# A change to a kernel

A Trainium2 kernel in Tile. Each change is traced through the code before it is run; then its result is given, and at the end why.

## The inputs

From the reference program:

~~~python
D_MODEL = 2048
BATCH = 1
SEQ = 512
DEPTH = 1
CTX_LEN = 256
GRID_W = 64
D_MIX = D_MODEL
S5_WIDTH = D_MIX // 2
S5_GROUP = 16
S5_GROUPS = S5_WIDTH // S5_GROUP
S5_STATE = 64
DN_WIDTH = D_MIX - S5_WIDTH
DN_HEAD_DIM = 128
DN_HEADS = DN_WIDTH // DN_HEAD_DIM
DN_CONV = 5
DN_CHUNK = 64
N_IN = S5_WIDTH + 4 * DN_WIDTH + 4 * DN_HEADS
N_EXPERTS = 16
EXPERT_FF = D_MODEL // 2
EC_CAPACITY_FACTOR = 2
DEEPNORM_ALPHA = (2 * DEPTH) ** 0.25
DEEPNORM_BETA = (8 * DEPTH) ** -0.25
LN_EPS = 1e-5
RMS_EPS = 1e-6
kernel_name = "hybrid_s5_gdn_ec_dit_trunk"
_first_inputs = setup_inputs
_narrow_inputs = setup_inputs
~~~

The reference program's inputs, by name, type and shape:

~~~text
x: float32 [1, 512, 2048]
c: float32 [1, 2048]
ctx: float32 [1, 256, 2048]
c_ctx: float32 [2048]
ada_w: float32 [1, 2048, 12288]
ada_b: float32 [1, 12288]
w_in: float32 [1, 2048, 5152]
w_out: float32 [1, 2048, 2048]
s5_lam_re: float32 [1, 2, 64, 64]
s5_lam_im: float32 [1, 2, 64, 64]
s5_log_step: float32 [1, 2, 64]
s5_b_re: float32 [1, 2, 64, 64, 16]
s5_b_im: float32 [1, 2, 64, 64, 16]
s5_c_re: float32 [1, 2, 64, 16, 64]
s5_c_im: float32 [1, 2, 64, 16, 64]
s5_d: float32 [1, 1024]
s5_glu_w: float32 [1, 1024, 1024]
s5_glu_b: float32 [1, 1024]
dn_conv_w: float32 [1, 5, 3072]
dn_a_log: float32 [1, 2, 8]
dn_dt_bias: float32 [1, 2, 8]
dn_norm_w: float32 [1, 128]
ln1_g: float32 [1, 2048]
ln1_b: float32 [1, 2048]
ln2_g: float32 [1, 2048]
ln2_b: float32 [1, 2048]
router_w: float32 [1, 2048, 16]
exp_w1: float32 [1, 16, 2048, 1024]
exp_w3: float32 [1, 16, 2048, 1024]
exp_w2: float32 [1, 16, 1024, 2048]
~~~

## The kernel

This version passes the check below. Parts that the changes do not touch are left out, as marked.

~~~python
import itertools, math
PR=[12, 12, 5, 10, 3]
from contextlib import ExitStack
import numpy as np
import concourse.bass as bass
import concourse.tile as tile
from concourse import mybir
from concourse.masks import make_identity
F32 = mybir.dt.float32
F32R = mybir.dt.float32r
I32 = mybir.dt.int32
AF = mybir.ActivationFunctionType
# ... lines 13 to 17 left out
D = 2048
# ... lines 19 to 22 left out
KT = D // 128
# ... lines 24 to 35 left out
def mp(K, shape=(128, 4, 128), tag="mp"):
    return K.ps.tile(list(shape), F32, name=tag, tag=tag, bufs=K.banks[tag])
def pp(K, n=512):
    t = K.ps.tile([128, 512], F32, name="pp", tag="pp", bufs=K.banks["pp"])
    return t[:, :n]
def rsqrt(K, pool, y, x, shape, tag="rs"):
# ... lines 42 to 51 left out
def exp_acc(K, pool, y, x, shape, tag="xa"):
# ... lines 53 to 77 left out
def constants(K):
    nc = K.nc
    cp = K.const
    K.ident = cp.tile([128, 128], F32, name="ident")
    make_identity(nc, K.ident)
    with K.tc.tile_pool(name="ctmp", bufs=1) as tp:
# ... lines 84 to 86 left out
        K.sel32 = cp.tile([128, 32], F32, name="sel32")
        nc.vector.tensor_scalar(K.sel32, i2, 0.0, None, op0=ALU.is_equal)
        K.sel16 = K.sel32[:, 0:16]
# ... lines 90 to 92 left out
        K.eye16 = cp.tile([128, 16], F32, name="eye16")
        nc.vector.tensor_scalar(K.eye16, i16, 0.0, None, op0=ALU.is_equal)
# ... lines 95 to 97 left out
        K.par = cp.tile([128, 2], F32, name="par")
        nc.vector.tensor_scalar(K.par[:, 0:1], t, 0.0, None, op0=ALU.is_equal)
        nc.vector.tensor_scalar(K.par[:, 1:2], t, 16.0, None, op0=ALU.is_equal)
        K.i16 = cp.tile([96, 16, 16], F32, name="i16")
        g = tp.tile([96, 16, 16], I32, name="tg")
        nc.gpsimd.iota(g, pattern=[[1, 16], [-1, 16]], base=0, channel_multiplier=0)
        nc.vector.tensor_scalar(K.i16, g, 0.0, None, op0=ALU.is_equal)
    K.half = cp.tile([128, 2], F32, name="half")
    nc.gpsimd.memset(K.half, 0.0)
    nc.gpsimd.memset(K.half[0:64, 0:1], 1.0)
    nc.gpsimd.memset(K.half[64:128, 1:2], 1.0)
# ... lines 109 to 115 left out
    K.cT = K.const.tile([128, KT, 32], F32, name="cT", tag="cT")
# ... lines 117 to 129 left out
    K.cols = K.const.tile([128, 128], F32, name="cols")
# ... lines 131 to 142 left out
    K.glub = K.const.tile([128, 8], F32, name="glub")
    nc.scalar.activation(K.glub, pc[:, 0:8], AF.Copy, scale=0.5)
    K.nw = K.const.tile([128, 1], F32, name="nw")
# ... lines 146 to 148 left out
    K.cw = K.const.tile([128, 5, 24], F32, name="cw")
# ... lines 150 to 152 left out
    K.gbias = K.const.tile([64, 1], F32, name="gbias")
    K.nega = K.const.tile([64, 1], F32, name="nega")
# ... lines 155 to 160 left out
    exp_acc(K, p0, K.nega, al, [64, 1], tag="na")
    nc.vector.tensor_scalar(K.nega, K.nega, -1.0, None, op0=MUL)
def ada_chunk(K, I, pool, c0, nk=8, bufs=2):
# ... lines 164 to 166 left out
    for k0 in range(0, KT, nk):
        aw = pool.tile([128, nk, 512], F32, name="aw", tag="aw", bufs=bufs)
        nc.sync.dma_start(aw, ap(src, c0 + k0 * 128 * 6 * D, [[6 * D, 128], [128 * 6 * D, nk], [1, 512]]))
# ... lines 170 to 181 left out
def ada_cols(K, I, pool, c0, dst, m, **kw):
# ... lines 183 to 188 left out
    yield from ()
def ada_vec(K, I, pool, c0, dst, m, nk, bufs):
# ... lines 191 to 193 left out
    for k0 in range(0, KT, nk):
        aw = pool.tile([128, nk, 512], F32, name="aw", tag="aw", bufs=bufs)
        nc.sync.dma_start(aw, ap(I["ada_w"], c0 + k0 * 128 * 6 * D, [[6 * D, 128], [128 * 6 * D, nk], [1, 512]]))
# ... lines 197 to 202 left out
        if AVY:
            yield
# ... lines 205 to 213 left out
def ada_pair(K, I, pool, c0, dst, n):
# ... lines 215 to 219 left out
    for k0 in range(0, KT, nk):
        aw = pool.tile([128, 512 * AWK[1]], F32, name="aw", bufs=AWB)[:, 0:2 * w * nk].rearrange("p (k s c) -> p k s c", k=nk, s=2)
        for s in range(2):
            nc.sync.dma_start(aw[:, :, s], ap(src, (1 - s) * D + c0 + k0 * 128 * 6 * D, [[6 * D, 128], [128 * 6 * D, nk], [1, w]]))
# ... lines 224 to 233 left out
def phase_in(K, I, accp, keep):
# ... lines 235 to 239 left out
    with K.tc.tile_pool(name="p0", bufs=1) as p0:
# ... lines 241 to 246 left out
        def columns(xt, k0, n, load):
            c0 = 128 * (k0 % 4)
            if load:
                for b in range(4):
                    nc.sync.dma_start(xt[:, b, c0:c0 + load], ap(I["x"], 16 * b * D + 128 * k0, [[D, 16], [64 * D, 8], [1, load]]))
                nc.sync.dma_start(xt[:, 4:6, c0:c0 + load], ap(I["ctx"], 128 * k0, [[D, 128], [128 * D, 2], [1, load]]))
# ... lines 253 to 263 left out
        for k0, n in steps:
# ... lines 265 to 309 left out
def split_w(K, src, off, pitch, nk, M=128, pool=None):
# ... lines 311 to 325 left out
def proj_steps(K, I, c0, ctx, S):
    S.pl = pp(K)
    S.pc = pp(K, NC) if ctx else None
    for k0 in range(0, KT, K.wk):
# ... lines 330 to 335 left out
        yield
def proj(K, I, c0, ctx):
    S = Ctx()
# ... lines 339 to 341 left out
def proj_store(K, I, which, h):
    nc = K.nc
    ctx = which in (1, 2)
    S = Ctx()
    yield from proj_steps(K, I, 1024 + 1024 * which + 128 * h, ctx, S)
# ... lines 347 to 375 left out
    K.tm = K.gtp.tile([128, 6, 128], F32, name="tm")
# ... lines 377 to 398 left out
        V.tensor_scalar(q, q, K.nega, None, op0=MUL)
# ... lines 400 to 407 left out
    K.neg = K.gtp.tile([128, 6, 64], F32, name="neg")
# ... lines 409 to 424 left out
    K.ZW = []
    for i in range(2):
        K.ZW.append((K.dn.tile([128, 12, 128], F32, name=f"zw{i}"), K.dn.tile([128, 6, 64], F32, name=f"xt{i}")))
    K.M32 = K.dn.tile([128, 12, 32], F32, name="m32")
# ... lines 429 to 434 left out
def dn_front(K, h, S):
# ... lines 436 to 442 left out
    yield
    gc = [tm[:, :, 32 * d + h] for d in range(2)]
    be = [tm[:, :, 64 + 32 * d + h] for d in range(2)]
    S.kd = dn.tile([128, 2, 6], F32, name="kd", bufs=3)
    S.gl = dn.tile([128, 2, 6], F32, name="gl", bufs=3)
    dts = []
    for d in range(2):
# ... lines 450 to 459 left out
        G.affine_select(dt, dt, pattern=[[0, 6], [1, 128]], compare_op=ALU.is_ge, fill=-1e30, base=0, channel_multiplier=-1)
# ... lines 461 to 464 left out
    yield
    ss = dn.tile([128, 10], F32, name="ss")
    S.rn = rn = dn.tile([128, 10], F32, name="rn", bufs=3)
    S.kn = kn = dn.tile([128, 6, 128], F32, name="kn", bufs=3)
    for a, n in HALVES:
# ... lines 470 to 475 left out
        yield
    S.qT = qT = dn.tile([128, NL], F32, name="qT", bufs=2)
    conv_silu(K, h, [(rawq[:, :NL], 0, NL)], qT, rawq, V)
    yield
# ... lines 480 to 487 left out
    yield
    S.kT = kT = dn.tile([128, NT], F32, name="kT", bufs=1)
    for a, n in HALVES:
# ... lines 491 to 494 left out
        yield
    S.U = U = dn.tile([128, 12, 128], F32, name="U", bufs=2)
    for a, n in HALVES:
# ... lines 498 to 506 left out
        yield
    us = K.us[h % 2]
    nc.sync.dma_start(ap(us, 0, [[128, 128], [UP, 12], [1, 128]]), U)
    S.Ub = dn.tile([96, 16, 16], F32, name="Ub", tag="dO", bufs=2)
    nc.sync.dma_start(S.Ub, ap(us, 0, [[UP // 8, 96], [128, 16], [1, 16]]))
    S.qk = qk = dn.tile([128, 2, 4, 128], F32, name="qk", bufs=2)
    dq = qk[:, 1]
    G.tensor_tensor(dq, gb[:, 0:4], bc(gc[1][:, 0:4][:, :, None], [128, 4, 128]), op=SUB)
    G.affine_select(dq, dq, pattern=[[0, 4], [-1, 128]], compare_op=ALU.is_ge, fill=-1e30, base=0, channel_multiplier=1)
# ... lines 516 to 522 left out
    yield
def dn_values(K, h, S):
# ... lines 525 to 532 left out
    yield
    S.qd = []
# ... lines 535 to 538 left out
    yield
    S.vt = vt = dn.tile([128, 6, 128], F32, name="vt", bufs=2)
    for a, n in HALVES:
# ... lines 542 to 545 left out
        yield
def dn_inverse(K, h, S):
# ... lines 548 to 556 left out
    for m in range(15, 0, -1):
# ... lines 558 to 560 left out
        if m % 5 == 0:
            yield
# ... lines 563 to 568 left out
    for pr in range(2):
# ... lines 570 to 579 left out
    yield
# ... lines 581 to 584 left out
    yield
# ... lines 586 to 597 left out
    yield
# ... lines 599 to 606 left out
    yield
# ... lines 608 to 626 left out
    yield
# ... lines 628 to 635 left out
    yield
# ... lines 637 to 643 left out
    yield
def dn_scan(K, h, S):
# ... lines 646 to 652 left out
    S.po = po = mp(K, tag="po")
# ... lines 654 to 667 left out
    yield
    first = True
    for i in range(6):
        for d in range(2):
# ... lines 672 to 694 left out
            yield
    yield from dn_finish(K, h, S)
def dn_finish(K, h, S):
# ... lines 698 to 707 left out
    yield
# ... lines 709 to 718 left out
    rsqrt(K, dn, f, so, [128, 4], tag="ro")
    V.tensor_tensor(f, f, sc, op=MUL)
    on = S.qk[:, 0]
# ... lines 722 to 725 left out
    S.zs = zs
    if h + 8 < PARTS[-1][0]:
        nc.sync.dma_start(K.dnd[h], zs)
    yield
def chain(*gens):
    for g in gens:
        yield from g
def merge(*parts):
    live = [[g, n, 0] for g, n in parts]
    while live:
        e = min(live, key=lambda x: x[2] / x[1])
        e[2] += 1
        try:
            next(e[0])
# ... lines 740 to 911 left out
def s5_lags(K, sp, bt, pO, bb, cT):
# ... lines 913 to 919 left out
    for i in range(2):
# ... lines 921 to 923 left out
        for d in range(2):
            A.activation(Bz[:, :, :, :, d], b4, AF.Copy, scale=K.half[:, 1 - d:2 - d])
# ... lines 926 to 946 left out
    K.ds5 = sp.tile([128, 16], F32, name="ds5")
# ... lines 948 to 952 left out
        pr = bc(pw[:, :, 0, g:g + 4].rearrange("p j g -> p g j")[:, :, :, None], sh)
# ... lines 954 to 961 left out
def s5_states(K, sp, VT):
# ... lines 963 to 965 left out
    for q in range(32):
# ... lines 967 to 991 left out
        yield
# ... lines 993 to 1024 left out
        py = mp(K, (128, 4, 64))
# ... lines 1026 to 1040 left out
    K.nc.gpsimd.tensor_tensor(lo, src, hi.bitcast(F32), op=SUB)
# ... lines 1042 to 1066 left out
def s5_glu(K, I, pool):
# ... lines 1068 to 1076 left out
    yield
    for m in range(8):
        pz = pp(K)
        for k0 in range(0, 8, 4):
# ... lines 1081 to 1090 left out
        yield
def mix_tiles(K, I, k0, n, hi, lo):
    c = max(1, 4 // n)
    for m0 in range(0, KT, c):
        wh, wl = split_w(K, I["w_out"], 128 * m0 + k0 * 128 * D, D, n, M=128 * c)
        for j in range(c):
# ... lines 1097 to 1100 left out
            yield m0 + j, pz
def mix_parts(K, I, gp, parts):
    nc = K.nc
    V, A = nc.vector, nc.scalar
    for k0, n in parts:
# ... lines 1106 to 1109 left out
        for m, pz in mix_tiles(K, I, k0, n, hi, lo):
# ... lines 1111 to 1119 left out
            yield
def ada_rest(K, I):
    nc = K.nc
    cols = [K.const.tile([128, KT, 1], F32, name=f"ada{s}") for s in range(2, 6)]
    K.g1, K.sh2, K.sc2, K.g2 = cols
    for s, dst in zip(range(2, 6), cols):
        for ch in range(4):
            f = ada_vec if 4 * (s - 2) + ch in AV else ada_cols
            yield from f(K, I, K.ada, s * D + ch * 512, dst[:, 4 * ch:4 * ch + 4], 1, nk=K.nka[0], bufs=K.nka[1])
            yield
    nc.vector.tensor_scalar(K.sc2, K.sc2, 1.0, None, op0=ADD)
    yield
# ... lines 1132 to 1135 left out
    K.A = K.const.tile([128, KT], F32, name="colA")
    K.B = K.const.tile([128, KT], F32, name="colB")
# ... lines 1138 to 1140 left out
    K.wr_ = pool.tile([128, KT, 32], F32, name="wrt")
    r = K.const.tile([128, 512], F32, name="rt", tag="cT")
    K.sW, K.aff, K.slot = (r[:, o:o + n * NE].rearrange("p (a e) -> p a e", e=NE) for o, n in ((0, 2), (32, 4), (96, 4)))
    K.iota64 = r[:, 160:224]
# ... lines 1145 to 1163 left out
    K.ln2 = r[:, 224:256].rearrange("p (a k) -> p a k", a=2)
# ... lines 1165 to 1188 left out
    K.mv = p3.tile([128, 4, 2], F32, name="mv")
# ... lines 1190 to 1192 left out
    K.rstd = p3.tile([128, 4], F32, name="rstd")
# ... lines 1194 to 1212 left out
    V.tensor_tensor(l, pl, l, op=SUB)
    V.tensor_tensor(l, l, bc(K.rstd[:, :, None], sh), op=MUL)
    V.tensor_tensor(l, l, bc(K.sW[:, 1:2, :], sh), op=ADD)
    mx = p3.tile([128, 4], F32, name="lmx")
    V.tensor_reduce(mx, l, axis=AX.X, op=ALU.max)
    V.tensor_tensor(l, l, bc(mx[:, :, None], sh), op=SUB)
    e = p3.tile(sh, F32, name="lex")
    exp_acc(K, p3, e, l, sh)
    V.tensor_reduce(mx, e, axis=AX.X, op=ADD)
    V.reciprocal(mx, mx)
    V.tensor_tensor(K.aff, e, bc(mx[:, :, None], sh), op=MUL)
    pt = mp(K, (NE, 4, 128))
    for b in range(4):
        T.transpose(pt[:, b], K.aff[:, b], K.ident)
    w = p3.tile([NE, NL], F32, name="wk", tag="yT", bufs=3)
    V.tensor_copy(w.rearrange("e (r w) -> e w r", r=8), pt.rearrange("e b (w r) -> e (b w) r", r=8))
    m8 = p3.tile([NE, 8], F32, name="m8", bufs=2)
    for i in range(8):
        V.max(out=m8, in_=w)
        V.match_replace(out=w, in_to_replace=m8, in_values=w, imm_value=-1.0)
    s = p3.tile([NE, NL], F32, name="sl", tag="yT", bufs=3)
    c = p3.tile([NE, NL], F32, name="cu", tag="yT", bufs=3)
    sl = p3.tile([NE, NL], F32, name="slt", tag="yT", bufs=3)
    one = p3.tile([NE, 1], F32, name="one16")
    nc.gpsimd.memset(one, 1.0)
    V.tensor_scalar(s, w, 0.0, None, op0=ALU.is_lt)
    V.tensor_tensor_scan(c, bc(one, [NE, NL]), s, 0.0, op0=MUL, op1=ADD)
    V.tensor_tensor(c, c, s, op=MUL)
    V.tensor_scalar(sl.rearrange("e (w r) -> e r w", r=8), c.rearrange("e (r w) -> e r w", r=8), -1.0, None, op0=ADD)
    pt = mp(K, (128, 4, NE))
    for b in range(4):
        T.transpose(pt[:, b], sl[:, 128 * b:128 * b + 128], K.ident[:NE, :NE])
    V.tensor_copy(K.slot, pt)
def gather(K, pr, ep, S):
    nc = K.nc
    V, A, T = nc.vector, nc.scalar, nc.tensor
    oh = ep.tile([128, 4, 2, 64], F32, name="oh")
    for a in range(2):
        V.tensor_tensor(oh[:, :, a], bc(K.iota64[:, None, :], [128, 4, 64]), bc(K.slot[:, :, 2 * pr + a:2 * pr + a + 1], [128, 4, 64]), op=ALU.is_equal)
    S.oh = ohf = oh.rearrange("p b a s -> p b (a s)")
    S.selT = ep.tile([128, KT, 128], F32, name="selT")
    for q in range(4):
        pg = pp(K).rearrange("p (a b) -> p a b", a=4)
        for j in range(4):
            k = 4 * q + j
            for b in range(4):
                T.matmul(pg[:, j], K.y[:, k, b], ohf[:, b], start=(b == 0), stop=(b == 3))
        for j in range(4):
            k = 4 * q + j
            A.activation(S.selT[:, k], pg[:, j], AF.Identity, scale=K.A[:, k:k + 1], bias=K.B[:, k:k + 1])
        yield
def load(K, shape, src, gate=None, n=None):
    if gate is None and K.pre:
        return K.pre.pop(0)
    i, K.nw_ = K.nw_, K.nw_ + 1
    if 0 <= i - K.nws < NWX:
        t = K.wy.tile(shape, F32, name=f"wy{i}")
    else:
        t = K.ws.tile(shape, F32, name="ws", tag="ws", bufs=K.nws)
    if gate is not None:
        K.nc.gpsimd.tensor_copy(t[:, 0, 0:1], gate)
    t = t[:, :n]
    K.nc.sync.dma_start(t, src)
    return t
def load_in(K, I, pr, k0, w, a, gate=None):
    return load(K, [128, 2, FF], ap(I[("exp_w1", "exp_w3")[w]], (2 * pr + a) * D * FF + k0 * 128 * FF, [[FF, 128], [128 * FF, 2], [1, FF]]), gate)
def begin(K, I, gates):
    n = len(K.pre)
    for i, g in enumerate(gates, n):
        K.pre.append(load_in(K, I, 0, 2 * (i // 4), i // 2 % 2, i % 2, g))
def slots(K, pr, S):
    V, A, T = K.nc.vector, K.nc.scalar, K.nc.tensor
    S.G = K.ep2.tile([128, NL], F32R, name="G")
    pg = pp(K)
    for b in range(4):
        T.transpose(pg[:, 128 * b:128 * b + 128], S.oh[:, b], K.ident)
    A.copy(S.G, pg)
    pg = pp(K, 2)
    for b in range(4):
        T.matmul(pg, S.oh[:, b], K.aff[:, b, 2 * pr:2 * pr + 2], start=(b == 0), stop=(b == 3))
# ... lines 1293 to 1299 stand in the diff
        ws = {}
        for w in range(2):
# ... lines 1302 to 1307 stand in the diff
                    for a in range(2):
                        T.matmul(acc4[2 * w + c][64 * a:64 * a + 64], S.selT[:, k, 64 * a:64 * a + 64], ws[w, a][:, kk, 512 * c:512 * c + 512],
                                 start=(k == 0), stop=(k == KT - 1), tile_position=(0, 64 * a))
        if k0 + 2 < KT:
            fill(k0 // 2 + 1)
def hidden(K, S, fill):
    nc = K.nc
    V, A, T = nc.vector, nc.scalar, nc.tensor
    acc4 = S.acc4
    hid = K.ep2.tile([128, 2, 512], F32, name="hid", tag="row", bufs=2)
    for c in range(2):
        A.activation(hid[:, c], acc4[c], AF.Tanh, scale=0.5)
        V.scalar_tensor_tensor(hid[:, c], hid[:, c], 1.0, acc4[c], op0=ADD, op1=MUL)
        V.scalar_tensor_tensor(hid[:, c], hid[:, c], 0.5, acc4[2 + c], op0=MUL, op1=MUL)
    fill()
    S.hT = K.ep2.tile([128, 8, 128], F32, name="hT")
    for c in range(2):
        pt = pp(K).rearrange("p (a b) -> p a b", a=4)
        for j in range(4):
            T.transpose(pt[:, j], hid[:, c, 128 * j:128 * j + 128], K.ident)
        A.copy(S.hT[:, 4 * c:4 * c + 4], pt)
def load_out(K, I, pr, a, f, n, c0, w):
    return load(K, [128, n, w], ap(I["exp_w2"], (2 * pr + a) * D * FF + f * 128 * D + c0, [[D, 128], [128 * D, n], [1, w]]))
def expert_out(K, I, pr, S, fill):
    T = K.nc.tensor
    step = 0
    for h in range(2):
        acc = [mp(K, (128, 512)) for _ in range(2)]
        for f0 in range(0, 8, 2):
            ws = [load_out(K, I, pr, a, f0, 2, 1024 * h, 1024) for a in range(2)]
            for f in range(2):
                for c in range(2):
                    for a in range(2):
                        T.matmul(acc[c][64 * a:64 * a + 64], S.hT[:, f0 + f, 64 * a:64 * a + 64], ws[a][:, f, 512 * c:512 * c + 512],
                                 start=(f0 + f == 0), stop=(f0 + f == 7), tile_position=(0, 64 * a))
            step += 1
            if step < 8:
                fill(step)
        for c in range(2):
            gated(K, S, 2 * h + c, acc[c])
    fill(8)
def expert_last(K, I, pr, S):
    T = K.nc.tensor
    acc = [mp(K, (128, 512)) for _ in range(2)]
    for f0 in range(0, 8, 2):
        ws = [load_out(K, I, pr, a, f0, 2, 0, 1024) for a in range(2)]
        for f in range(2):
            for c in range(2):
                for a in range(2):
                    T.matmul(acc[c][64 * a:64 * a + 64], S.hT[:, f0 + f, 64 * a:64 * a + 64], ws[a][:, f, 512 * c:512 * c + 512],
                             start=(f0 + f == 0), stop=(f0 + f == 7), tile_position=(0, 64 * a))
    for c in range(2):
        gated(K, S, c, acc[c])
    step = 0
    finish_rows(K)
    K.fin = []
    for c in range(2, 4):
        acc = mp(K, (128, 512))
        for f0, n in ((0, 4), (4, 4)) if c == 2 else ((0, 4), (4, 2), (6, 2)):
            ws = [load_out(K, I, pr, a, f0, n, 512 * c, 512) for a in range(2)]
            for f in range(n):
                for a in range(2):
                    T.matmul(acc[64 * a:64 * a + 64], S.hT[:, f0 + f, 64 * a:64 * a + 64], ws[a][:, f], start=(f0 + f == 0), stop=(f0 + f == 7),
                             tile_position=(0, 64 * a))
            if step < 3:
                scatter_chunk(K, S, step)
            for b in ((0,), (1, 2), (3,), ())[min(step, 3)]:
                fin = mp(K, (128, 512), "po") if b == 0 else pp(K) if b == 3 else mp(K, (128, 512))
                T.matmul(fin, K.ident, K.acc[:, b, 1536:2048], start=True, stop=False)
                K.fin.append(fin)
            step += 1
        gated(K, S, c, acc, c == 3)
    scatter_chunk(K, S, 3, True)
def gated(K, S, c, acc, end=False):
    nc = K.nc
    t = K.ep2.tile([128, 2, 512], F32R, name="yp", tag="row", bufs=2)
    y = K.ep2.tile([128, 512], F32, name="ypf")
    nc.vector.scalar_tensor_tensor(y, acc, S.gc, K.g2r[:, 512 * c:512 * c + 512], op0=MUL, op1=MUL)
    nc.scalar.copy(t[:, 0], y)
    (nc.vector if end else nc.gpsimd).tensor_tensor(t[:, 1], y, t[:, 0].bitcast(F32), op=SUB)
    S.yp[c] = t
def scatter_chunk(K, S, c, end=False):
    s = slice(512 * c, 512 * c + 512)
    t = S.yp.pop(c)
    for b in range(4):
        ps = K.fin[b] if end else pp(K)
        for i in range(2):
            K.nc.tensor.matmul(ps, S.G[:, 128 * b:128 * b + 128], t[:, i], start=not end and i == 0, stop=i == 1)
        if not end:
            K.nc.vector.tensor_tensor(K.acc[:, b, s], K.acc[:, b, s], ps, op=ADD)
        if K.st2 is not None:
            K.nc.vector.bn_stats(K.st2[:, b, c], ps if end else K.acc[:, b, s])
            if not end:
                K.nc.gpsimd.tensor_tensor(K.acc[:, b, s], K.acc[:, b, s], K.lg2[:, s], op=MUL)
def on_rows(K, dst, cols, scale=1.0, n=4):
    for q in range(n):
        pt = pp(K)
        for j in range(4):
            K.nc.tensor.transpose(pt[:, 128 * j:128 * j + 128], bc(cols[:, 4 * q + j:4 * q + j + 1], [128, 128]), K.ident)
        K.nc.scalar.activation(dst[:, 512 * q:512 * q + 512], pt, AF.Copy, scale=scale)
# ... lines 1408 to 1413 stand in the diff
        lg = pool.tile([128, 8, 128], F32, name="ln1g", tag="row", bufs=2)
        on_rows(K, lg.rearrange("p k c -> p (k c)"), K.cols[:, 96 + 8 * h:104 + 8 * h], ALPHA, 2)
        s = slice(1024 * h, 1024 * h + 1024)
# ... lines 1417 to 1425 stand in the diff
    G = nc.gpsimd
    t = K.yh("ln2", F32).rearrange("p (a q) n -> p a (q n)", a=4)
    K.lg2, K.x6 = t[:, 0], t[0:6, 1]
    for i, nm in enumerate(("ln2_g",) * 4 + ("ln2_b",) * 2):
        nc.sync.dma_start(K.x6[i:i + 1], I[nm][None, :])
    i6 = t[0:6, 2, 40:41].bitcast(I32)
    K.s6 = t[0:6, 2, 32:34]
    G.iota(i6, pattern=[[0, 1]], base=0, channel_multiplier=1)
    nc.vector.tensor_single_scalar(i6, i6, 1, op=ALU.bitwise_and)
    nc.vector.tensor_scalar(K.s6[:, 0:1], i6, 1.0, None, op0=MUL)
    nc.vector.tensor_scalar(K.s6[:, 1:2], i6, -2.0, 1.0, op0=MUL, op1=ADD)
    K.n6 = t[:, 2, 0:24].rearrange("p (b r) -> p b r", b=4)
    G.memset(K.n6, 1.0)
    on_rows(K, K.lg2, K.ln2[:, 0])
def finish_rows(K):
    nc = K.nc
    K.row6 = K.ws.tile([128, D], F32R, name="row6", tag="ws", bufs=K.nws)[0:6]
    nc.scalar.copy(K.row6, K.x6)
    nc.gpsimd.tensor_scalar(K.x6, K.x6, K.s6[:, 0:1], 1.0, op0=MUL, op1=MUL)
    nc.vector.scalar_tensor_tensor(K.row6, K.row6.bitcast(F32), K.s6[:, 1:2], K.x6, op0=MUL, op1=ADD)
def finish(K, I, O, ep):
    nc = K.nc
    V, A, T = nc.vector, nc.scalar, nc.tensor
    mv = ep.tile([128, 4, 2], F32, name="mv2")
    for b in range(4):
        V.bn_aggr(mv[:, b], K.st2[:, b].rearrange("p a b -> p (a b)"))
    ve = ep.tile([128, 4], F32, name="ve2")
    rs = ep.tile([128, 4], F32, name="rs2")
    V.tensor_scalar(ve, mv[:, :, 1], 1e-5, None, op0=ADD)
    rsqrt(K, ep, rs, ve, [128, 4])
    nm = ep.tile([128, 4], F32, name="nm2")
    nh = ep.tile([128, 4], F32R, name="nh2", tag="ve2")
    V.scalar_tensor_tensor(nm, mv[:, :, 0], -1.0, rs, op0=MUL, op1=MUL)
    V.tensor_copy(nh, nm)
    V.tensor_copy(K.n6[:, :, 0:2], bc(nh.bitcast(F32)[:, :, None], [128, 4, 2]))
    V.tensor_tensor(K.n6[:, :, 2:4], bc(nm[:, :, None], [128, 4, 2]), bc(nh.bitcast(F32)[:, :, None], [128, 4, 2]), op=SUB)
    pt = mp(K)
    for b in range(4):
        T.transpose(pt[0:6, b, :], K.n6[:, b], K.ident)
    l6 = K.ep2.tile([128, 4, 128], F32R, name="l6", tag="ypf")[0:6]
    A.copy(l6, pt[0:6])
    s = slice(1536, 2048)
    for b in range(4):
        V.scalar_tensor_tensor(K.acc[:, b, s], K.fin[b], rs[:, b:b + 1], K.lg2[:, s], op0=MUL, op1=MUL)
    for b in range(4):
        for h in range(2):
            for c in (2 * h, 2 * h + 1):
                s = slice(512 * c, 512 * c + 512)
                x = K.acc[:, b, s]
                ps = pp(K) if c % 2 else mp(K, (128, 512))
                T.matmul(ps, l6[:, b], K.row6[:, s], start=True, stop=True)
                if c == 3:
                    V.tensor_tensor(x, x, ps, op=ADD)
                elif c == 0 and b:
                    w = ep.tile([128, 512], F32, name="w6", tag="oh")
                    A.activation(x, x, AF.Copy, scale=rs[:, b:b + 1])
                    A.copy(w, ps)
                    nc.gpsimd.tensor_tensor(x, x, w, op=ADD)
                else:
                    V.scalar_tensor_tensor(x, x, rs[:, b:b + 1], ps, op0=MUL, op1=ADD)
            s = slice(1024 * h, 1024 * h + 1024)
            nc.sync.dma_start(ap(O, 16 * b * D + 1024 * h, [[D, 16], [64 * D, 8], [1, 1024]]), K.acc[:, b, s])
def hybrid_trunk_kernel(tc, I, O):
    nc = tc.nc
    K = Ctx()
    K.nc, K.tc = nc, tc
    with ExitStack() as es:
        P = lambda *a, **k: es.enter_context(tc.tile_pool(*a, **k))
        K.const = P(name="const", bufs=1)
        pss = ExitStack()
        K.ps = pss.enter_context(tc.tile_pool(name="psp", bufs=1, space=PSUM))
        K.adb = "pp"
        K.banks = dict(mp=1, pp=1, early=4, tr=2)
        dr = P(name="dr", bufs=1, space=DRAM)
        K.xTd = dr.tile([128, KT, NL], F32, name="xTd")
        K.gsc = dr.tile([64, NT], F32, name="gsc")
        K.pab = dr.tile([128, NT], F32, name="pab")
        K.us = [dr.tile([12 * UP], F32, name=f"us{i}") for i in range(2)]
        K.z16 = [[dr.tile([96, 256], F32, name=f"z16{i}{w}") for w in range(2)] for i in range(2)]
        K.dnd = dr.tile([8, 128, NL], F32, name="dnd")
        K.pj = [dr.tile([128, NT], F32, name=f"pj{i}") for i in range(32)]
        K.us5 = dr.tile([G5, 16, 8, 96], F32, name="us5")
        K.tp = dr.tile([4, 8, 16, 2, 128], F32, name="tp5")
        K.tb = dr.tile([16, 16, 4, 2, 128], F32, name="tb5")
        K.cl = [dr.tile([128, 8, 2, 128], F32, name=f"cl5{i}") for i in range(8)]
        K.lmd = dr.tile([128, 256], F32, name="lmd")
        K.k2 = dr.tile([G5, 16, 2, 9, 16], F32, name="k2")
        K.gd = dr.tile([8, 128, NL], F32, name="gd")
        K.s5d = dr.tile([8, 128, NL], F32, name="s5d")
        K.yd = dr.tile([G5, 16, 8, 64], F32, name="yd")
# ... lines 1516 to 1519 left out
        K.yh = lambda name, dt=F32R: yhp.tile([128, KT, NL], dt, name=name, tag="yh")
        ws = es.enter_context(ExitStack())
        K.wp = ws.enter_context(right("w"))
        K.nsp, K.sv = 0, SV[0]
        K.wb, K.wk = (2,2), 4
        hl, hc, us, mos, adas, vk, vh = (ExitStack() for _ in range(7))
        hinl = hl.enter_context(right("hinl"))
        K.up = us.enter_context(right("u"))
        hinc = hc.enter_context(right("hinc"))
        K.hin = [(K.yh("hi"), hinl.tile([128, KT, NL], F32R, name="lo")),
                 tuple(hinc.tile([128, KT, NC], F32R, name=w) for w in ("hic", "loc"))]
# ... lines 1531 to 1537 left out
        K.wx = None
# ... lines 1539 to 1543 left out
        K.wx = wxs.enter_context(right("wx"))
        pss.close()
        K.ps = pss.enter_context(tc.tile_pool(name="psx", bufs=1, space=PSUM, reuse_waits="tile"))
        K.adb = "ada"
        K.sv = SV[1]
        K.banks = dict(mp=4, pp=3, ada=1)
        ada = ada_rest(K, I)
        K.nka = NKB
        with right("ada1") as K.ada:
            for _ in range(NN[0]):
                next(ada)
            with left("s5par") as base:
                with left("s5tmp") as tmp:
                    pars = s5_prep(K, I, base, tmp, *par)
                for _ in range(NN[1]):
                    next(ada)
# ... lines 1560 to 1564 left out
                for _ in range(NN[2]):
                    next(ada)
                for _ in range(NN[3]):
                    next(ada)
# ... lines 1569 to 1573 left out
            with left("s5a") as t:
                st = s5_states(K, t, VT)
                for i, (_, n, _) in enumerate(CHAINS):
                    for _ in range(n // 2):
                        next(st)
# ... lines 1579 to 1585 left out
            with left("s5b") as t2:
                s5_outputs(K, t2, VT, Y)
        vh.close()
        K.gtp = vk.enter_context(left("gtp"))
        with left("glu") as gp:
            s5_gelu(K, gp)
            gates(K, gp)
        for h in range(8):
            merge((proj_store(K, I, 1, h), 1))
            merge((proj_store(K, I, 2, h), 1))
        for w, h in PRE:
            merge((proj_store(K, I, w, h), 1))
        wxs.close()
        hc.close()
        pss.close()
        K.ps = pss.enter_context(tc.tile_pool(name="psy", bufs=1, space=PSUM, reuse_waits="tile"))
        K.banks = dict(zip(('front','inv','scan0','scan1','po','pp','ada'), [1, 1, 1, 1, 1, 2, 1]))
        with left("dn") as K.dn:
            K.dnb = 2
            dn_persist(K)
            K.wx = K.dn
            K.sv = SV[2]
            Sh = [Ctx() for _ in range(8)]
            todo = REST
            for t in range(10):
                run = []
                if 0 <= t - 2 < 8:
                    run.append((dn_scan(K, t - 2, Sh[t - 2]), PR[0]))
                if 0 <= t - 1 < 8:
                    run.append((dn_inverse(K, t - 1, Sh[t - 1]), PR[1]))
                    run.append((dn_values(K, t - 1, Sh[t - 1]), PR[2]))
                if t < 8:
                    run.append((dn_front(K, t, Sh[t]), PR[3]))
                if todo:
                    now, todo = todo[:4], todo[4:]
                    run.append((chain(*(proj_store(K, I, w, h) for w, h in now)), PR[4] * len(now)))
                elif K.hin:
                    K.hin = None
                    us.close()
                    hl.close()
                    K.mo = mos.enter_context(right("mo"))
                    gp = mos.enter_context(right("mix"))
                    ad = adas.enter_context(right("ada2"))
                merge(*run)
            K.ada = ad
            K.nka = NKA
            merge((ada, (17 - NA) * AR), (chain(s5_glu(K, I, gp), mix_parts(K, I, gp, PARTS[:2])), 42))
            adas.close()
            zp = mos.enter_context(right("zp"))
            router_prep(K, I, zp)
            K.opz = operand(zp, PARTS[-1][1], "z")
            merge((mix_parts(K, I, gp, PARTS[2:-1]), 17))
            for i, k in enumerate(range(PARTS[-1][0], 16)):
                split_op(K, K.opz[0][:, i], K.opz[1][:, i], Sh[k - 8].zs)
        K.wx = None
        vk.close()
        pss.close()
        K.ps = P(name="psz", bufs=1, space=PSUM, reuse_waits="tile")
        K.banks = dict(mp=4, pp=3, po=1)
        K.nws = NWS
        K.ws = P(name="ws", bufs=1, reuse_waits="tile")
        with tc.tile_pool(name="p3", bufs=1, reuse_waits="tile") as p3:
            i64 = p3.tile([128, 64], I32, name="i64")
            nc.gpsimd.iota(i64, pattern=[[1, 64]], base=0, channel_multiplier=0)
            nc.vector.tensor_copy(K.iota64, i64)
            K.pre, K.nw_ = [], 0
            begin(K, I, [K.Y[:, 15 - (NG - 1 - i) * YS, 0:1] for i in range(NG)])
            plog = mixer_out(K, I, p3)
            mos.close()
            ws.close()
            wy = ExitStack()
            K.wy = wy.enter_context(right("wy"))
            route(K, plog, p3)
        with tc.tile_pool(name="ep", bufs=1, reuse_waits="tile") as ep, ExitStack() as e2s:
            es.enter_context(tc.manual_schedule(engines={mybir.EngineType.PE}))
            K.st2 = None
            S = [Ctx() for _ in range(8)]
            nxt = gather(K, 0, ep, S[0])
            next(nxt)
            for pr in range(8):
# ... lines 1666 to 1684 stand in the diff
                    K.st2 = ep.tile([128, 4, 4, 6], F32, name="st2")
                    expert_last(K, I, pr, S[pr])
                    break
# ... lines 1688 to 1696 stand in the diff
                            scatter_chunk(K, S[pr], c)
                            next(nxt)
                expert_out(K, I, pr, S[pr], fill_out)
            finish(K, I, O, ep)
_INS = ["x", "c", "ctx", "c_ctx", "ada_w", "ada_b", "w_in", "w_out", "s5_lam_re", "s5_lam_im", "s5_log_step",
        "s5_b_re", "s5_b_im", "s5_c_re", "s5_c_im", "s5_d", "s5_glu_w", "s5_glu_b", "dn_conv_w", "dn_a_log",
        "dn_dt_bias", "dn_norm_w", "ln1_g", "ln1_b", "ln2_g", "ln2_b", "router_w", "exp_w1", "exp_w3", "exp_w2"]
_WHOLE = ("x", "c", "ctx", "c_ctx")
_OUTS = [((1, NL, D), "float32")]
def kernel(**inputs):
    import concourse.bacc as _bacc
    from concourse.bass_utils import run_bass_kernel_spmd as _run
    nc = _bacc.Bacc("TRN2", target_bir_lowering=False, num_devices=1)
    arrays, I = {}, {}
    for name in _INS:
        a = np.ascontiguousarray(inputs[name])
        arrays[f"in_{name}_dram"] = a
        t = nc.dram_tensor(f"in_{name}_dram", a.shape, mybir.dt.from_np(a.dtype), kind="ExternalInput").ap()
        I[name] = t if name in _WHOLE else t[0]
    outs = []
    for i, (shape, dtype) in enumerate(_OUTS):
        outs.append(nc.dram_tensor(f"out_{i}_dram", shape, mybir.dt.from_np(np.dtype(dtype)), kind="ExternalOutput").ap())
    with tile.TileContext(nc, schedule_with_timeline_sim=True) as tc:
        hybrid_trunk_kernel(tc, I, outs[0])
    r = _run(nc, [arrays], core_ids=[0])
    return r.results[0]["out_0_dram"]
~~~

## The check

Each version is built for the chip and then run in the instruction-level simulator with its race detector on. The run must end, and the outputs must be finite and agree with the reference within bounds. A version can fail by a data race, a semaphore race, a deadlock, NaN or inf, wrong values, a read of memory that it has not written, or a refusal by the build. The simulator fills memory that was never written with NaN and refuses most reads of bytes that still belong to an earlier tile. Tile gives a tile its slot at its first write; tiles of one tag take their slots in the order in which the code first writes them, while other ready work may be reordered; a deadlock over slots is found when the kernel is built.

## Change 1, to the kernel above

~~~diff
--- before.py
+++ after.py
@@ -1293,7 +1293,7 @@
     S.gc = K.ep2.tile([128, 1], F32, name="gc", bufs=2)
     for a in range(2):
         V.tensor_copy(S.gc[64 * a:64 * a + 64], pg[64 * a:64 * a + 64, a:a + 1])
-def expert_in(K, I, pr, S, fill):
+def expert_in(K, I, pr, S, fill, half=lambda step: None):
     T = K.nc.tensor
     S.acc4 = acc4 = [mp(K, (128, 512)) for _ in range(4)]
     for k0 in range(0, KT, 2):
@@ -1302,6 +1302,8 @@
             for a in range(2):
                 ws[w, a] = load_in(K, I, pr, k0, w, a)
         for w in range(2):
+            if w:
+                half(k0 // 2)
             for kk in range(2):
                 k = k0 + kk
                 for c in range(2):
@@ -1408,6 +1410,9 @@
 def acc_start(K, I, pool):
     nc = K.nc
     K.acc = pool.tile([128, 4, D], F32, name="acc")
+    K.g2r = pool.tile([128, D], F32, name="g2r", tag="g2r")
+    on_rows(K, K.g2r, K.g2[:, :, 0])
+    yield
     lb = K.ws.tile([128, 2, FF], F32, name="ln1b", tag="ws", bufs=K.nws).rearrange("p a b -> p (a b)")
     on_rows(K, lb, K.cols[:, 112:128], ALPHA)
     for h in range(2):
@@ -1417,9 +1422,6 @@
         for b in range(4):
             nc.vector.tensor_tensor(K.acc[:, b, s].rearrange("p (k c) -> p k c", k=8), K.y[:, 8 * h:8 * h + 8, b], lg, op=MUL)
             (nc.vector if b % 2 else nc.gpsimd).tensor_tensor(K.acc[:, b, s], K.acc[:, b, s], lb[:, s], op=ADD)
-    yield
-    K.g2r = pool.tile([128, D], F32, name="g2r", tag="g2r")
-    on_rows(K, K.g2r, K.g2[:, :, 0])
     yield
 def finish_prep(K, I, ep):
     nc = K.nc
@@ -1666,19 +1668,17 @@
                 S[pr].yp = {}
                 def fill_in(step):
                     if pr == 0:
-                        if step in (1, 3, 5):
-                            next(nxt)
-                    elif step == 2:
+                        return
+                    if step == 2:
                         scatter_chunk(K, S[pr - 1], 2)
                         slots(K, pr, S[pr])
                         scatter_chunk(K, S[pr - 1], 3)
                     elif pr == 7 and step == 4:
                         finish_prep(K, I, ep)
-                expert_in(K, I, pr, S[pr], fill_in)
+                expert_in(K, I, pr, S[pr], fill_in, lambda step: next(nxt) if pr == 0 and step in (1, 3, 5) else None)
                 if pr == 0:
                     wy.close()
                     K.ep2 = e2s.enter_context(right("ep2"))
-                    slots(K, pr, S[pr])
                 nxt = gather(K, pr + 1, ep, S[pr + 1]) if pr < 7 else iter(())
                 hidden(K, S[pr], lambda: next(nxt, None))
                 if pr == 7:
@@ -1688,9 +1688,14 @@
                 if pr == 0:
                     begun = acc_start(K, I, K.ep2)
                 def fill_out(step):
-                    if pr == 0 and step in (1, 2):
-                        next(begun)
-                    if step == 3:
+                    if pr == 0:
+                        if step == 1:
+                            slots(K, pr, S[pr])
+                        if step in (3, 5):
+                            next(begun)
+                        if step == 8:
+                            next(nxt)
+                    elif step == 3:
                         next(nxt)
                     if step == (8 if pr == 0 else 7):
                         for c in range(2):
~~~

### Trace

1. The hunks in order.
 - `expert_in` gains a parameter `half`, called as `half(k0 // 2)` before the `w == 1` matmuls. It touches whatever the caller passes, here `gather`'s PSUM tag `pp` and `selT`.
 - `acc_start` now writes `K.g2r` first, then yields. After that come `lb` (tag `ws`) and two `ln1g` tiles (tag `row`, bufs 2), and a second yield.
 - `fill_in` does nothing for pr 0. The three `next(nxt)` calls move to `half` at steps 1, 3, 5. `slots(K, 0, S[0])` leaves the place before `hidden`.
 - `fill_out` for pr 0: `slots` at step 1, `next(begun)` at 3 and 5, `next(nxt)` at 8. For other pairs, `next(nxt)` stays at step 3.

2. Does the moved gather still write `selT` before its readers? `gather` yields after each q, and q writes `S.selT[:, 4q..4q+3]`. The first `next(nxt)` before the loop does q = 0.
 - `half(1)` runs in trip k0 = 2 and writes k = 4..7, first read in trip k0 = 4.
 - `half(3)` runs at k0 = 6 and writes 8..11, read from k0 = 8.
 - `half(5)` runs at k0 = 10 and writes 12..15, read from k0 = 12.
 The `pg` banks come from `pp` (3), while `acc4` holds the four `mp` banks, so the open accumulation groups share no bank with `gather`. Each write precedes its reads.

3. Are the generator counts right for pr 0? `gather(K, 1, ...)` has four yields. They are taken by `hidden`'s `fill()` (one), step 8 (one), and the two trips of `for c in range(2)` with `next(nxt)` at step 8. That makes four. `begun` has two yields, taken at 3 and 5. No StopIteration arises.

4. Are `S.gc` and `K.g2r` written before `gated` reads them? In `expert_out`, h = 0 runs f0 = 0, 2, 4, 6, giving steps 1 to 4, and then `gated(K, S, 0, ..)` and `gated(K, S, 1, ..)`. `S.gc` is written at step 1 by `slots`, and `K.g2r` at step 3 by the first half of `acc_start`. Both come earlier in program order. `S.G` is read only by `scatter_chunk` at step 8. `K.acc` is filled at step 5, before the step 8 additions. By name and order these reads are covered; the slots remain to be checked.

5. What does `slots` read, now that it is later? `T.transpose(pg[...], S.oh[:, b], K.ident)` and `T.matmul(pg, S.oh[:, b], ...)`. `S.oh` comes from `oh = ep.tile([128, 4, 2, 64], F32, name="oh")`, in `ep`, opened with `bufs=1`. There is one slot for that tag. Question: is another `oh` written before the last read of pair 0's `oh`?
 - After `expert_in` for pr 0: `nxt = gather(K, pr + 1, ep, S[pr + 1])`.
 - Then `hidden(K, S[pr], lambda: next(nxt, None))`, whose `fill()` starts that generator. Its first act is `V.tensor_tensor(oh[:, :, a], ...)`, the first write of pair 1's `oh`.
 - Next it issues 16 matmuls `T.matmul(pg[:, j], K.y[:, k, b], ohf[:, b], ...)` that read the new `oh`.
 - Only later, in `expert_out` at step 1, does `slots(K, 0, S[0])` read the old `oh`.

6. Can the slot be handed over? The old tile is released only after all its accessors, and these include the eight PE instructions in `slots`. The new `oh` gets the slot at its first write, hence after that release. The PE is under `tc.manual_schedule(engines={mybir.EngineType.PE})`, so its instructions keep program order: `gather(1)` q = 0 matmuls, the transposes for `hT`, the first eight matmuls of `expert_out`, then `slots`. The chain closes:
 - `gather(1)` matmuls wait for VectorE's write of the new `oh`;
 - that write waits for the release of the old `oh`;
 - the release waits for `slots`' PE reads;
 - those reads stand behind `gather(1)`'s matmuls on the PE.
 That is a cycle. The removed call before `nxt = gather(...)` was the one that finished the old `oh` first. For pr ≥ 1, `slots(K, pr, ...)` still runs in `fill_in` step 2, ahead of `gather(pr + 1)`, so only pair 0 is affected.

7. Could the new `oh` land in another slot? Neither tile gives a `tag` or `bufs`, so both take the name as tag and the pool's single buffer. `finish` also uses `tag="oh"` from `ep`, which agrees with one shared slot. No second buffer exists.

8. The tag `row`, bufs 2, in `ep2` is shared by `hid`, `yp` and `ln1g`. Question: does the new order still fit? Formerly both `ln1g` tiles came at step 1, before any `yp`. Now:
 - `hid` takes one slot in `hidden`;
 - after step 4, `gated` writes `yp` for c = 0 and c = 1, which take the free slot and, once `hid` is finished, the other;
 - at step 5, `acc_start` asks for `ln1g` (h = 0) through `on_rows`.
 The two `yp` tiles are read last by `scatter_chunk(K, S[0], c)` at step 8. So `ln1g` waits for PE matmuls at step 8. On the PE, `on_rows` issues two transposes for h = 0 and two for h = 1 into `pp`, which has 3 banks. ScalarE's copies into `lg` cannot run, so these banks are not freed and the fourth transpose blocks the PE before step 8. Independently, scatter's addition to `K.acc` needs the values made from `lg`. This second cycle also holds on every schedule.

9. The remaining places. `lb` at step 5 comes from `ws`, between weight loads of that tag; it is read by the `acc_start` additions, which sit behind the `ln1g` fault. `slots` at step 1 uses two `pp` tiles with no open `pp` group across it, since `expert_out`'s `acc` is in `mp`. The engines and operands of the moved instructions are unchanged, so no new legality question arises. The closed-over `pr` is read within the same trip.

10. Weighing. Data order by name is sound, but two cycles exist: `oh` (bufs 1) across `hidden`, and `row` (bufs 2), with the 3 banks of `pp`, across steps 4 to 8. The `oh` cycle is met first, and neither depends on timing, because PE order is fixed. Releases wait for all accessors, so no stale read or race comes ahead of it. The forecast is that the build will find a deadlock over slots.

Verdict before the run: it deadlocks (chance of passing: 3 in 100).

### Result

The version deadlocked.

~~~text
DeadlockException: Deadlock detected!
Tile ln2_20641 (needed by I-20642, InstDMACopy from kernel.py::1432) is waiting for a slot of tag 'yh' of pool 'yh' (bufs=1); all of that tag's slots are held by mixed_14768.
Tile oh_17115 (needed by I-17116, InstTensorTensor from kernel.py::1251) is waiting for a slot of tag 'oh' (without tag= or offset=, a tile's tag is its name) of pool 'ep' (bufs=1); all of that tag's slots are held by oh_16846.
If the tiles on a line above must be live at the same time, raise bufs= for their tag or give some of them another tag.
  line 1724, in kernel: with tile.TileContext(nc, schedule_with_timeline_sim=True) as tc:
~~~

## Trying a fix

Step 6 found it: `oh_17115`, first written by I-17116 at line 1251, is pair 1's tile; `oh_16846` is pair 0's. The `ln2_20641` wait on `mixed_14768` likely lies downstream. Step 8's `row` cycle, absent from the message, is mended as well.

~~~diff
--- before.py
+++ after.py
@@ -1681,5 +1681,5 @@
                     K.ep2 = e2s.enter_context(right("ep2"))
                 nxt = gather(K, pr + 1, ep, S[pr + 1]) if pr < 7 else iter(())
-                hidden(K, S[pr], lambda: next(nxt, None))
+                hidden(K, S[pr], lambda: next(nxt, None) if pr else slots(K, pr, S[pr]))
                 if pr == 7:
                     K.st2 = ep.tile([128, 4, 4, 6], F32, name="st2")
@@ -1691,6 +1691,6 @@
                     if pr == 0:
                         if step == 1:
-                            slots(K, pr, S[pr])
-                        if step in (3, 5):
+                            next(nxt)
+                        if step in (3, 4):
                             next(begun)
                         if step == 8:
~~~

For pair 0, `slots` now runs inside `hidden`, and `gather(1)` starts at step 1, so the old `oh` is read before the new one is written. Both `ln1g` tiles come at step 4, before either `yp`. `gather(1)` is still advanced four times (steps 1, 8, 8, 8) and `begun` twice. No tile grows. The remaining risk is a slot wait in `ws` or `pp`; every such holder is used earlier on the PE, so a pass is likely. Chance of passing: 88 in 100.

The patched version passed the check.

The pass confirms that the two moves together clear the build; the `row` move was not tested alone, and the patched version was not run on a chip. That the `ln2` wait lies downstream was a guess at left-out lines, borne out by a pass without a `yh` edit. The patch cures both cycles. It gives up `slots` at step 1 and moves `gather(1)`'s first quarter out of `hidden`. A second `oh` buffer, if space allows, would break the `oh` cycle too, but not the `row` cycle. The sentence "every such holder is used earlier on the PE" does not hold for `lb`, which takes a `ws` slot but is written by ScalarE and read by VectorE and GpSimd only. The value of `NWS` is in left-out lines, so that the `ws` slots suffice rests on the pass.

## Why change 1 failed

The code and the message give the rule: a one-slot tag passes to the next tile only after the last access of the earlier one, and an engine kept in program order must not need the new tile ahead of those accesses. Before the change, pair 0's `slots` call stood ahead of `nxt = gather(...)`, so the PE finished the old tile first.

On a chip. The build stops while the instructions are being ordered, so no program exists and nothing reaches a chip.

The trace in hindsight. Steps 5 to 7 decided it. Two statements are false.

Step 4: `S.G` is not "read only by `scatter_chunk` at step 8". Chunks 2 and 3 of pair 0 read it later, through `scatter_chunk(K, S[pr - 1], ...)` in pair 1's `fill_in` at step 2. The verdict stands.

Step 8: it is not "two transposes for h = 0 and two for h = 1". Each `on_rows` call with n = 2 fills two `pp` tiles by eight transposes. The block comes at the fourth of these tiles, hence at the thirteenth transpose, not at "the fourth transpose".

The `row` cycle of step 8 still follows from the code, but no run showed it alone. The patched version lacks it: `if step in (3, 4):` puts both `ln1g` tiles before the `yp` writes, since `fill(4)` comes before `gated`.

To carry over. When the last uses of a tile move later, check whether code in between writes a tile of the same tag that needs its slot, and whether an engine kept in program order must get past work that depends on the new tile before it reaches those uses, or work that they depend on.
